# A change to a kernel

A Trainium2 kernel in raw Bass. Each change is traced through the code before it is run; then its result is given, and at the end why.

## The inputs

From the reference program:

~~~python
D_MODEL = 1024
BATCH = 1
SEQ = 1024
DEPTH = 1
GMLP_WIDTH = 512
GMLP_GROUPS = 8
GMLP_HEAD = GMLP_WIDTH // GMLP_GROUPS
CHUNK = 128
S5_WIDTH = 256
S5_GROUP_CH = 16
S5_GROUPS = S5_WIDTH // S5_GROUP_CH
S5_STATE = 64
P_TOTAL = 2 * GMLP_WIDTH + S5_WIDTH + 2 * D_MODEL
N_EXPERTS = 16
CAPACITY_FACTOR = 2
EXPERT_FF = 2048
EPS = 1e-6
HEAD_DIM = 128
HEADS_PER_GROUP = 4
DILATION_GROUPS = ((128, 1), (512, 4), (2048, 16))
N_GROUPS = 3
ATT_WIDTH = HEADS_PER_GROUP * HEAD_DIM
QKV_WIDTH = N_GROUPS * ATT_WIDTH
BAND_BLOCK = 128
LRU_WIDTH = D_MODEL
LRU_BLOCKS = 16
LRU_BLOCK_DIM = LRU_WIDTH // LRU_BLOCKS
CONV_WIDTH = 4
LRU_C = 8.0
N_BRANCHES = 2
NORM_EPS = 1e-6
NEG_INF = -1e30
SPLIT_SIZES = (QKV_WIDTH, QKV_WIDTH, QKV_WIDTH, ATT_WIDTH, LRU_WIDTH, LRU_WIDTH, N_BRANCHES * D_MODEL)
IN_WIDTH = 3 * QKV_WIDTH + ATT_WIDTH + 2 * LRU_WIDTH + N_BRANCHES * D_MODEL
_drawn_inputs = setup_inputs
def setup_inputs(seed=0):
    out = dict(first_inputs(seed))
    for name, value in second_inputs(seed + 1).items():
        if name != "x":
            out[name + "_2"] = value
    return out
def setup_inputs(seed=0):
    import zlib
    import numpy as np
    out = dict(_drawn_inputs(seed))
    spreads = {}
    factors = {'norm1_g': 3.227,
     'b_gate': 8.0,
     'gmlp_ln_g': 6.155,
     'gmlp_ln_b': 5.856,
     's5_lam_re': 200.0,
     's5_lam_im': 24.304,
     's5_log_dt': 79.424,
     's5_b_re': 149.784,
     's5_b_im': 140.304,
     's5_c_re': 172.504,
     's5_c_im': 107.4,
     's5_b_glu': 23.855,
     'norm2_g': 4.029,
     'final_g': 2.755,
     'b_mod_2': 4.299,
     'g_pre_2': 3.155,
     'conv_b_2': 6.723,
     'b_rg_2': 64.0,
     'b_ig_2': 64.0,
     'g_post_2': 11.455}
    for name, (base, spread) in spreads.items():
        noise = np.random.default_rng([zlib.crc32(name.encode()), seed]).standard_normal(out[name].shape)
        drawn = base * np.exp(spread * noise) if base else spread * noise
        out[name] = __import__('jax').numpy.asarray(drawn.astype(out[name].dtype))
    for name, factor in factors.items():
        out[name] = (out[name] * factor).astype(out[name].dtype)
    return out
~~~

## The kernel

This version passes the check below. Parts that the changes do not touch are left out, as marked.

~~~python
from contextlib import ExitStack
import concourse.bass as bass
from concourse import mybir
F32 = mybir.dt.float32
F32R = mybir.dt.float32r
U32 = mybir.dt.uint32
ALU = mybir.AluOpType
ACT = mybir.ActivationFunctionType
AX_X = mybir.AxisListType.X
P = 128
SEQ = 1024
DM = 1024
# ... lines 13 to 21 left out
FF = 2048
CAP = 2 * SEQ // NE
LIST = (HALF + CAP) // 2
EPS = 1e-6
HEADS = 4
ORDER = (1, 4, 8)
HEAD_DIM = 128
NEG = -1e30
TWO_PI = 6.283185307179586
ROUND_MAGIC = 12582912.0
PI_PARTS = (6.28125, 0.0019340515136718750, 1.2556659146030e-06)
I_S, I_U, I_V, I_MERGE, I_WOUT = 0, 2, 6, 10, 30
I_MOD, I_GATEROW, I_ATT = 38, 54, 62
I_PAIR, I_LATE, N_STREAM = 74, 134, 154
N_B, N_A, N_WO = 8, 4, 8
SPLIT_TILES = [i for i in range(I_PAIR) if i >= I_MERGE + 4 and not I_MOD <= i < I_ATT]
FRONT_LOW = [I_S, I_S + 1, I_U, I_U + 1, I_U + 2, I_U + 3, I_V, I_V + 1, I_V + 2, I_V + 3] + [I_MERGE + i for i in range(4)]
FRONT_HIGH = [I_U, I_U + 1, I_V, I_V + 1, I_V + 2, I_V + 3, I_U + 2, I_U + 3] + [I_MERGE + i for i in range(4)]
SPLIT_TILES[SPLIT_TILES.index(I_WOUT) - 2:SPLIT_TILES.index(I_WOUT) + 2] = [I_WOUT + 1, I_WOUT - 2, I_WOUT - 1, I_WOUT]
HIGH_ON_ACT = FRONT_HIGH + [i for i in SPLIT_TILES if I_WOUT + 2 <= i < I_MOD]
def slot_of(i):
    if i < I_U:
        return 4 + i
    if i < I_V:
        return 6 + (i - I_U) % 2
    if i < I_MERGE:
        return i - I_V
    if i < I_WOUT:
        return 12 if i == I_MERGE + 17 else (i - I_MERGE) % 4
    if i < I_MOD:
        return i - I_WOUT
    if i < I_GATEROW:
        return 8 + i - I_MOD if i < I_MOD + 4 else (i - I_MOD - 4) % 8
    if i < I_ATT:
        return 13 + i - I_GATEROW
    return (i - I_ATT) % 4
def loads_in_slot(i):
    return sum(slot_of(j) == slot_of(i) for j in range(i + 1))
def tile_before(i):
    return max((j for j in range(i) if slot_of(j) == slot_of(i)), default=None)
ROUTER_ORDER = [("wout", tt, 0) for tt in range(4)] + [("wout", 0, 1), ("wout", 1, 1)]
ROUTER_ORDER += [("xT", 0, 0), ("xT", 0, 1), ("wout", 2, 1), ("lT", 0), ("xT", 1, 0), ("xT", 1, 1), ("wout", 3, 1), ("lS", 0)]
ROUTER_ORDER += [("lT", 1), ("xT", 2, 0), ("xT", 2, 1), ("xT", 3, 0), ("xT", 3, 1), ("lS", 1), ("lT", 2), ("lT", 3), ("lS", 2)]
ROUTER_ORDER += [("lS", 3), ("wout", 4, 0), ("pT", 0), ("wout", 4, 1), ("wout", 5, 0), ("wout", 5, 1), ("xT", 4, 0), ("xT", 4, 1)]
ROUTER_ORDER += [("wout", 6, 0), ("lT", 4), ("xT", 5, 0), ("xT", 5, 1), ("wout", 6, 1), ("lS", 4), ("lT", 5), ("wout", 7, 0)]
ROUTER_ORDER += [("lS", 5), ("xT", 6, 0), ("xT", 6, 1), ("lT", 6), ("xT", 7, 0), ("wout", 7, 1), ("lS", 6), ("xT", 7, 1)]
ROUTER_ORDER += [("lT", 7), ("lS", 7), ("pT", 1), ("pU", 1)]
WOUT_ORDER = [(tt, 0) for tt in range(4)] + [(tt, 1) for tt in range(4)] + [(tt, h) for tt in range(4, 8) for h in range(2)]
COLS = {}
for _name, _n in (("norm1", 8), ("norm2", 8), ("pre", 8), ("b_gate", 16), ("b_glu", 2), ("b_mod", 16),
                  ("conv_w", 32), ("conv_b", 8), ("b_rg", 8), ("b_ig", 8), ("lam", 8), ("c", 8)):
    COLS[_name] = (sum(n for _, n in COLS.values()), _n)
N_COLS = sum(n for _, n in COLS.values())
def last_fill_of_tile(i):
    if i < I_U:
        return 0, ("s", i, 1)
    if i < I_V:
        return 0, ("u", 2 * (i - I_U) + 1)
    if i < I_MERGE:
        return 0, ("v", 7)
    if i < I_WOUT:
        pair, o = divmod(i - I_MERGE, 5)
        f = 2 * pair
        return 0, (("GA", f, 1), ("GB", f, 1), ("A", f + 1, 1), ("GA", f + 1, 1), ("GB", f + 1, 1))[o]
    if i < I_MOD:
        return 0, ("wout",) + WOUT_ORDER[-1]
    if i < I_GATEROW:
        return 0, ("modrow", (i - I_MOD) // 4)
    if i < I_ATT:
        return 1, ("gaterow", (i - I_GATEROW) // 4)
    return 1, ("V", (i - I_ATT) // 4, 7)
LAST_ORDER = [(0, 0), (1, 0), (0, 1), (1, 1)] + [(tt, h) for tt in range(2, 8) for h in range(2)]
N_LRU_PAIRS, UNITS = 12, 6
PAIRS = [("lg", 0), ("lu", 0), ("lg", 1), ("lu", 1), ("lg", 2), ("lu", 2), ("GB", 0), ("lg", 3), ("lu", 3),
         ("GB", 1), ("GB", 2), ("GB", 3)]
for _u, _fill in enumerate((("gatt", 0), ("gatt", 1), ("GA", 0), ("GA", 1), ("GA", 2), ("GA", 3))):
    PAIRS += [("Q", _u), ("K", _u), _fill]
N_PAIRS = len(PAIRS)
GATES = ("lg", "GB", "GA", "gatt")
GATE_ROW = {"lg": 0, "GB": 8, "GA": 16, "gatt": 24}
GATE_PAIRS = [p for p in range(N_PAIRS) if PAIRS[p][0] in GATES]
# ... lines 103 to 109 stand in the diff
    if i == 3 * fill and p - 1 in GATE_PAIRS:
        events.append(("act", p - 1))
    if i == 2 + 3 * fill and p - 1 in GATE_PAIRS:
        events.append(("spill", p - 1))
    u, name = (p - N_LRU_PAIRS) // 3, PAIRS[p][0]
    if name in "QK" or p >= N_LRU_PAIRS:
        for j, (load, store) in enumerate((((1, 0), (1, 2)), ((1, 4), (1, 6)), ((2, 0), (2, 2)))):
            if 3 * u + j < 16:
                if ((p - N_LRU_PAIRS) % 3, i) == load:
                    events.append(("yload", 3 * u + j))
                if ((p - N_LRU_PAIRS) % 3, i) == store:
                    events.append(("ymul", 3 * u + j))
    return events
def recurrent_events(done):
    found = [(c, o, name) for c in range(8) for name, o in CHANNEL_STEPS if CHANNEL_AT[c] + o == done]
    return [(name, c) for c, o, name in sorted(found, key=lambda x: -x[1])]
def unit_events(u):
    base = N_LRU_PAIRS + 3 * u
    events = []
    for p, first in ((base, 4 if u else 0), (base + 1, 0)):
        for i in range(first, 7):
            events += product_events(p, i)
    q = base + 2
    last = u == UNITS - 1
    events += product_events(q, 0) + [("S", u, 0)] + product_events(q, 1) + [("S", u, 1), ("E", u, 0)]
    ahead = 2 if last else 3
    if not last:
        events += product_events(q, 2)
    for tt in range(NT):
        events.append(("PT", u, tt))
        if tt < NT - 1:
            events.append(("E", u, tt + 1))
        if tt < NT - 2:
            events.append(("S", u, tt + 2))
        if tt < 7 - ahead:
            events += product_events(q, tt + ahead)
        elif not last:
            events += product_events(q + 1, tt - 4)
        elif tt >= 6:
            events.append(("B0", tt - 6))
        events.append(("O", u, tt))
        if last:
            events += [("y", c) for c in {2: (4,), 3: (5, 6), 4: (7,), 5: (0, 1), 6: (2, 3)}.get(tt, ())]
    if last:
        events += [("act", q), ("spill", q)]
    return events
ORDER2 = []
for _p in range(N_LRU_PAIRS):
    for _i in range(7):
        ORDER2 += product_events(_p, _i) + recurrent_events(7 * _p + _i + 1)
for _u in range(UNITS):
    ORDER2 += unit_events(_u)
TURN_ORDER = [("B", 0, 0), ("B", 0, 1), ("B", 1, 0), ("B", 1, 1)]
for _i in range(NT):
    TURN_ORDER += [("OT", _i), ("B", 2 + _i // 2, _i % 2)]
TURN_ORDER += [("B", f, h) for f in (6, 7) for h in range(2)]
A_ORDER = [("A", f, h) for f in range(8) for h in range(2)]
W_HIGH_AT = {3: (0, 1), 4: (2, 3), 5: (4, 5), 6: (6,)}
def tile_end(slot):
    return 16 * sum(slot_of(i) == slot for i in range(I_PAIR))
SLOT_END = 16 * NE * 24 // 12
class Later:
    def __init__(self, sem, base):
        self.sem, self.base = sem, base
    def wait(self, eng, n):
        eng.wait_ge(self.sem, self.base + n)
class Banks:
    def __init__(self, banks, full, drained):
        self.banks, self.full, self.drained = banks, full, drained
        self.number, self.engine, self.nth, self.count, self.place = {}, [], [], {}, []
    def add(self, key, engine, bank=None):
        n = len(self.engine)
        self.number[key] = n
        self.count[engine] = self.count.get(engine, 0) + 1
        self.engine.append(engine)
        self.nth.append(self.count[engine])
        self.place.append(n % 8 if bank is None else bank)
    def bank(self, key):
        return self.banks[self.place[self.number[key]]]
    def wait_full(self, eng, key):
# ... lines 190 to 196 left out
        before = [m for m in range(n) if self.place[m] == self.place[n]]
# ... lines 198 to 259 left out
def list_fills_2(b):
# ... lines 261 to 277 left out
    for ev in ORDER2:
        if ev[0] == "gate":
# ... lines 280 to 294 left out
def build_program(nc, a, out):
    with ExitStack() as ctx:
# ... lines 297 to 377 left out
        root = small[:, 292:292 + 8]
# ... lines 379 to 501 left out
        ubufs = [at(48 * K, 1032), at(48 * K + 1032, 1032)]
        uc, ra, th, ii = [at((8 + i) * K, SEQ) for i in range(4)]
# ... lines 504 to 580 left out
        hT_high_ready = sem("hT_high_ready")
# ... lines 582 to 603 left out
        vn_ready, bnv_ready, bns_ready = sem("vn_ready"), sem("bnv_ready"), sem("bns_ready")
        brB_ready = sem("brB_ready")
# ... lines 606 to 631 left out
        lru_s_ready, uc_ready, lru_to_act, act_to_lru = (sem("lru_s_ready"), sem("uc_ready"), sem("lru_to_act"),
# ... lines 633 to 649 left out
        prod_done, p1_copied, c11_done, post_done = (Later(vn_ready, 8), Later(bnv_ready, 1), Later(bns_ready, 1),
# ... lines 651 to 654 left out
        tap_done, ii_done, yl_near_split = Later(hT_high_ready, 16), Later(xs_high_ready, 2 * NE), Later(scB_ready, 1)
# ... lines 656 to 684 left out
        def wait_split_tile(pe, i):
            if i in FRONT_LOW:
                pe.wait_ge(front_split, FRONT_LOW.index(i) + 1)
            else:
                pe.wait_ge(tile_split, SPLIT_TILES.index(i) + 1)
# ... lines 690 to 692 left out
        def tap(i, c):
            return cols[:, COLS["conv_w"][0] + 8 * i + c:COLS["conv_w"][0] + 8 * i + c + 1]
# ... lines 695 to 698 left out
        def _(sp):
# ... lines 700 to 890 left out
            for event in ORDER2:
                kind = event[0]
                if kind == "prod":
# ... lines 894 to 901 left out
                    if (p, i) == (N_LRU_PAIRS, 0):
                        sp.wait_ge(uc_ready, 8)
# ... lines 904 to 927 left out
                elif kind == "spill":
                    p = event[1]
                    gates_made.wait(sp, GATE_PAIRS.index(p) + 1)
                    row = GATE_ROW[PAIRS[p][0]] + 2 * PAIRS[p][1]
# ... lines 932 to 949 left out
                elif kind == "scan":
# ... lines 951 to 1010 left out
        def _(pool):
            n = [0]
            def step(ins):
                n[0] += 1
                ins.then_inc(pool_step, 1)
                pool.wait_ge(pool_step, n[0])
            def split_tiles(first, end):
                for i in SPLIT_TILES:
                    if first <= i < end:
                        raw = wait_tile(pool, i)
                        if i in HIGH_ON_ACT:
                            pool.wait_ge(tile_high_by_act, HIGH_ON_ACT.index(i) + 1)
                        else:
                            nc.gpsimd.tensor_copy(high_tile(i), raw).then_inc(tile_high_ready, 1)
                            before = SPLIT_TILES[:SPLIT_TILES.index(i) + 1]
# ... lines 1026 to 1165 left out
        def _(pe):
# ... lines 1167 to 1564 left out
            def product(p, i):
# ... lines 1566 to 1571 left out
                if i == 0 and p:
                    c11_done.wait(pe, p)
                if i in (1, 2, 3) and p:
                    post_done.wait(pe, 5 * (p - 1) + (0, 1, 4, 5)[i])
                if i == 4:
                    p1_copied.wait(pe, p + 1)
                if i in (5, 6):
                    post_done.wait(pe, 5 * p + i - 3)
# ... lines 1580 to 1585 left out
            for event in ORDER2:
# ... lines 1587 to 1589 left out
                elif kind == "gate":
                    c = event[1]
                    pe.wait_ge(uc_ready, c + 1)
                    rgig_loaded.wait(pe, 48)
                    for h in range(2):
                        for name, j in (("lr", 0), ("li", 1)):
                            bank = b2.wait_free(pe, (name, c, h))
                            mm(bank[:], rgig[c][:, j, :], uc[:, h * HALF:(h + 1) * HALF],
                               start=True, stop=True).then_inc(full2, 1)
                elif kind == "S":
                    u, tt = event[1:]
                    if tt == 0:
                        post_done.wait(pe, 5 * (N_LRU_PAIRS + 3 * u + 2))
                        c11_done.wait(pe, N_LRU_PAIRS + 3 * u + 2)
# ... lines 1604 to 1632 left out
                elif kind == "B0":
                    late_split.wait(pe, 1)
                    if event[1] == 0:
                        c11_done.wait(pe, N_PAIRS)
                        post_done.wait(pe, 5 * N_PAIRS)
# ... lines 1638 to 1684 left out
        def _(act):
            fn = nc.scalar.activation
            n = [0]
            def step(ins):
                n[0] += 1
                ins.then_inc(act_step, 1)
                act.wait_ge(act_step, n[0])
# ... lines 1692 to 1707 left out
            def first_roots(h):
                act.wait_ge(msq_ready, h + 1)
                fn(root[:, 4 * h:4 * h + 4], msq[:, 4 * h:4 * h + 4], ACT.Sqrt).then_inc(root_ready, 1)
# ... lines 1711 to 1858 left out
            def roots(n_, first, end):
                act.wait_ge(msq2_ready, n_)
                fn(root[:, first:end], msq[:, first:end], ACT.Sqrt).then_inc(root2_ready, 1)
# ... lines 1862 to 1954 left out
            def expert(e, another):
# ... lines 1956 to 1970 left out
                if not another:
                    nc.scalar.activation(root[:, 0:1], ident[:, 0:1], ACT.Sqrt)
# ... lines 1973 to 1992 left out
            for h in range(2):
                for tt in range(4 * h, 4 * h + 4):
# ... lines 1995 to 1999 left out
                    fn(junk(3), xf3[:, tt, :], ACT.Square, accum_out=root[:, tt:tt + 1]).then_inc(f_squares, 1)
# ... lines 2001 to 2034 left out
                if i in (0, 4, 6):
                    w_loaded[p % 2].wait(act, 32 * (p // 2 + 1))
                else:
                    sums_done.wait(act, p + 1)
                n_ = 7 * p + i
                if n_ >= 8:
                    prod_done.wait(act, n_ - 7)
                fn(w_hi[n_ % 8], chunk_raw[p % 2][i], ACT.Copy).then_inc(chunk_high.sem, 1)
            v_stored[0].wait(act, 128)
            for i in range(4):
                chunk_high_part(0, i)
            v_stored[1].wait(act, 128)
            for i in range(4, 7):
                chunk_high_part(0, i)
            gate_row_made.wait(act, 1)
            values_there(2, 0)
            values_there(2, 1)
            def first_quarter(p, bank):
                name, x = PAIRS[p]
                if name in GATES:
                    return temps[p % 2][:, 0], bank[:]
                if name == "lu":
                    return ubufs[0][:, 3:3 + HALF], bank[:]
                r = ORDER[x // 2]
                dst = (Qh if name == "Q" else Kh)[:, 0, :].rearrange("p (r l) -> p r l", r=r)[:, :, 0:HALF // r]
                return dst, bank[:].rearrange("p (l r) -> p r l", r=r)
            for event in ORDER2:
                kind = event[0]
                if kind == "prod":
                    p, i = event[1:]
                    if i == 0:
                        prod_done.wait(act, 7 * p + 1)
                        if p - 2 in GATE_PAIRS:
                            gates_stored[p % 2].wait(act, 32 * stores_before(p))
                        elif p >= 2:
                            post_done.wait(act, 5 * (p - 1))
                        fn(temps[p % 2][:, 0], psum[0][:], ACT.Copy).then_inc(p1_copied.sem, 1)
                    if i == 4:
                        prod_done.wait(act, 7 * p + 5)
                        name, x = PAIRS[p]
                        if name in GATES:
                            post_done.wait(act, 5 * p + 1)
                        elif name == "lu":
                            v_stored[0].wait(act, 192)
                            if x:
                                act.wait_ge(uc_ready, 2 * x - 1)
                        elif x:
                            b2.wait_full(act, ("S", x - 1, NT - 1))
                        else:
                            scanned.wait(act, 8)
                            hs_stored.wait(act, 16 * 8)
                        dst, src = first_quarter(p, psum[0])
                        fn(dst, src, ACT.Copy).then_inc(c11_done.sem, 1)
                    for j in W_HIGH_AT.get(i, ()) if p + 1 < N_PAIRS else ():
                        chunk_high_part(p + 1, j)
                elif kind == "act":
                    p = event[1]
                    post_done.wait(act, 5 * p + 5)
                    c11_done.wait(act, p + 1)
                    func = ACT.Silu if PAIRS[p][0] in ("lg", "gatt") else ACT.Sigmoid
                    for f in range(2):
                        x = temps[p % 2][:, 2 * f:2 * f + 2]
                        last = fn(x, x, func)
                    last.then_inc(gates_made.sem, 1)
                elif kind == "gate":
                    c = event[1]
                    scanned.wait(act, c)
                    for h in range(2):
                        hs = slice(h * HALF, (h + 1) * HALF)
                        bank = b2.wait_full(act, ("lr", c, h))
                        fn(ra[:, hs], bank[:], ACT.Sigmoid, bias=col("b_rg", c)).then_inc(drained2["act"], 1)
                        bank = b2.wait_full(act, ("li", c, h))
                        fn(ii[:, hs], bank[:], ACT.Sigmoid, bias=col("b_ig", c)).then_inc(drained2["act"], 1)
                    b2.wait_drained(act, ("li", c, 1))
                    act.wait_ge(lru_s_ready, 2)
                    if c:
                        hs_stored.wait(act, 16 * c)
                    fn(th, ra, ACT.Tanh, scale=lru_ns[:, c:c + 1])
                    fn(ra, ra, ACT.Exp, scale=lru_s[:, c:c + 1]).then_inc(decay_made.sem, 1)
                elif kind == "mix":
# ... lines 2115 to 2121 stand in the diff
                    c11_done.wait(act, p + 1)
                    if c:
                        act.wait_ge(lru_to_act, c)
                    else:
                        v_stored[1].wait(act, 192)
                    fn(uc, ubufs[c % 2][:, 3:3 + SEQ], ACT.Identity, scale=tap(0, c), bias=col("conv_b", c)).then_inc(
                        tap_done.sem, 1)
                elif kind == "root":
                    c = event[1]
                    act.wait_ge(lru_to_act, c + 1)
                    fn(th, th, ACT.Sqrt).then_inc(act_to_lru, 1)
                elif kind == "E":
                    m_ = NT * event[1] + event[2]
                    nw = 1 + has_previous(event[1] // 2, event[2])
                    act.wait_ge(sm_ready, m_ + 1)
                    for h in range(2):
                        last = fn(SM[m_ % 2][:, h, 0:nw * P], SM[m_ % 2][:, h, 0:nw * P], ACT.Exp,
                                  bias=nmax[:, m_ % 2, h:h + 1], accum_out=Ost[:, m_ % 4, 258 + h:259 + h])
                    last.then_inc(p_ready, 1)
                elif kind == "PT":
                    m_ = NT * event[1] + event[2]
                    nw = 1 + has_previous(event[1] // 2, event[2])
                    bank = b2.wait_full(act, event)
                    if m_ >= 2:
                        b2.wait_full(act, ("O", (m_ - 2) // NT, (m_ - 2) % NT))
                    fn(PTs[m_ % 2][:, 0:nw].rearrange("p a b c -> p (a b c)"), bank[:, 0:2 * nw * P],
                       ACT.Copy).then_inc(drained2["act"], 1)
                elif kind == "O":
                    m_ = NT * event[1] + event[2]
                    bank = b2.wait_full(act, event)
                    fn(Ost[:, m_ % 4, 0:256], bank[:, 0:256], ACT.Copy).then_inc(drained2["act"], 1)
                elif kind == "y":
                    c = event[1]
                    hs_loaded[c // 4].wait(act, 64)
                    fn(halves(yl_hi[:, c]), yl_raw(c), ACT.Copy).then_inc(yl_high_ready, 1)
            act.wait_ge(d_ready, 1)
            fn(dm_.rearrange("p g t a b -> p (g t a b)"), dm_.rearrange("p g t a b -> p (g t a b)"),
               ACT.Exp).then_inc(w_ready, 1)
            for tt in range(NT):
                b2.wait_drained(act, ("OT", tt))
                fn(att_hi[:, :, tt * P:(tt + 1) * P], att[:, :, tt * P:(tt + 1) * P], ACT.Copy).then_inc(att_high_ready, 1)
            def out_tile_high(j):
                out_loaded[j // 4].wait(act, 64)
                fn(out_hi[j // 4][:, j % 4].rearrange("p k n -> p (k n)"), out_raw[j // 4][:, j % 4],
                   ACT.Copy).then_inc(out_high.sem, 1)
            b2.wait_full(act, ("B", 7, 1))
            act.wait_ge(att_split, NT)
            for f in range(8):
                for h in range(2):
                    act.wait_ge(merged2_ready, 2 * f + h + 1)
                    fn(merged2_hi[:, f, h * HALF:(h + 1) * HALF], merged2(f, h), ACT.Copy).then_inc(merged2_high_ready, 1)
                if 2 <= f < 6:
                    out_tile_high(f - 2)
            b2.wait_full(act, ("A", 7, 1))
            for j in range(4, 8):
                out_tile_high(j)
            for n_, (tt, c) in enumerate(WOUT_ORDER):
                bank = b2.wait_full(act, ("wo", tt, c))
                act.wait_ge(squares_done, 16 + n_)
                fn(ojunk[:, c], bank[:], ACT.Square, accum_out=osum[:, 2 * tt + c:2 * tt + c + 1]).then_inc(squares_done, 1)
                if c:
                    act.wait_ge(msq_ready, 2 + tt + 1)
                    fn(root[:, tt:tt + 1], msq[:, tt:tt + 1], ACT.Sqrt).then_inc(root_ready, 1)
        @block.vector
        def _(dve):
            v = nc.vector
            n = [0]
            def step(ins):
                n[0] += 1
                ins.then_inc(dve_step, 1)
                dve.wait_ge(dve_step, n[0])
            def norm_scale(phase, h):
                c = slice(4 * h, 4 * h + 4)
                dve.wait_ge(squares_done, before_squares(phase, h) + 4)
                v.tensor_scalar(msq[:, c], ssum[:, c], 1.0 / DM, EPS, ALU.mult, ALU.add).then_inc(msq_ready, 1)
                dve.wait_ge(root_ready, before_squares(phase, h) // 4 + 1)
                step(v.reciprocal(rinv[:, c], root[:, c]))
            M = [misc[:, 16 * i:16 * i + 16] for i in range(32)]
            tt2, ts, stt = v.tensor_tensor, v.tensor_scalar, v.scalar_tensor_tensor
            lre, lim = M[0], M[1]
# ... lines 2202 to 2207 left out
            step(stt(M[8], M[12], -PI_PARTS[0], M[5], ALU.mult, ALU.add))
            step(stt(M[8], M[12], -PI_PARTS[1], M[8], ALU.mult, ALU.add))
            step(stt(M[8], M[12], -PI_PARTS[2], M[8], ALU.mult, ALU.add))
            step(ts(M[8], M[8], 0.5, 1.5707963, ALU.mult, ALU.min))
            step(ts(M[8], M[8], -1.5707963, None, ALU.max))
            step(stt(M[9], M[8], -1.0, M[8], ALU.mult, ALU.min))
            ts(M[9], M[9], 1.5707964, None, ALU.add).then_inc(s5_to_act, 1)
            def tile_low(i):
                if i < I_U:
                    dve.wait_ge(tile_high_ready, i + 1)
                else:
                    dve.wait_ge(tile_high_by_act, HIGH_ON_ACT.index(i) + 1)
# ... lines 2220 to 2223 left out
            def hT_low(first, end):
                for j in range(first, end):
# ... lines 2226 to 2228 left out
                    stt(hT_lo[:, k, hs], b1.bank(("hT", j))[:], col("norm1", k), hT_hi[:, k, hs].bitcast(F32), ALU.mult,
# ... lines 2230 to 2232 left out
            step(stt(M[13], sh, 2.0, ch, ALU.mult, ALU.mult))
            step(stt(M[14], sh, -2.0, sh, ALU.mult, ALU.mult))
            step(ts(M[15], M[14], 1.0, None, ALU.add))
            step(stt(M[16], ea, 1.0, th_, ALU.add, ALU.mult))
# ... lines 2237 to 2245 left out
            step(stt(tA[:, 0:DM], x1[3], 1.0, x1[3], ALU.mult, ALU.mult, accum_out=ssum[:, 3:4]))
# ... lines 2247 to 2254 left out
            step(v.reciprocal(rinv[:, 0:4], root[:, 0:4]))
# ... lines 2256 to 2335 left out
            def output_table(ri, d):
# ... lines 2337 to 2346 left out
                if ri:
                    step(stt(C_.rearrange("p m n c -> p (m n c)"), C_.rearrange("p m n c -> p (m n c)"), -1.0,
# ... lines 2349 to 2409 left out
            for q in range(4):
                last = stt(bsB[:, q], bank[:, q * P:(q + 1) * P], ln_b[:, q:q + 1], bsB[:, q], ALU.mult, ALU.add)
            last.then_inc(drained1["dve"], 1)
            b1.wait_drained(dve, ("zb", 0))
            for n_ in range(8):
# ... lines 2415 to 2418 left out
                step(stt(zt.rearrange("p (a b) -> p a b", a=4), bank[:].rearrange("p (a b) -> p a b", a=4), ln_g[:, q:q + 1],
# ... lines 2420 to 2434 left out
            def merge_b(f, h):
# ... lines 2436 to 2438 left out
                gate = (mt if f else mt0)[:, 2 * h + 1, :]
                tt2(gate, bank[:], gate, ALU.mult).then_inc(drained1["dve"], 1)
                b1.wait_drained(dve, ("B", f, h))
                tt2(m_, m_, gate, ALU.add).then_inc(merged_ready, 1)
# ... lines 2443 to 2492 left out
            def inverse_roots(n_, first, end):
                dve.wait_ge(root2_ready, n_)
                v.reciprocal(rinv[:, first:end], root[:, first:end]).then_inc(rinv2_ready, 1)
# ... lines 2496 to 2556 left out
            step(stt(junk7, x, 1.0, x, ALU.mult, ALU.mult, accum_out=sq7))
# ... lines 2558 to 2568 left out
            stt(shifts[0:NE, :], gif[0][0:NE, :], float(CAP - HALF), places[0:NE, :], ALU.add,
# ... lines 2570 to 2597 left out
            def moved(e):
                return stt(found, places, codeT[:, e:e + 1], table_banks[e // 4][:, e % 4 * CAP:(e % 4 + 1) * CAP],
# ... lines 2600 to 2603 left out
            stt(idx_gather, codeT[:, 0:1], float(HALF - CAP), moveT[:, 0:1], ALU.add, ALU.add).then_inc(idx_ready, 1)
# ... lines 2605 to 2613 left out
            step(stt(idxT[:, 0:NE], codeT, float(HALF - CAP), moveT, ALU.add, ALU.add))
            stt(idx_last, codeT[:, NE - 1:NE], float(HALF - CAP), moveT[:, NE - 1:NE], ALU.add, ALU.add)
# ... lines 2616 to 2619 left out
            def turned_rows_low(banks, j, high):
                dve.wait_ge(xs_high_ready, high)
                for t in range(4):
                    last = stt(xsT_lo[:, 4 * j + t, :], banks[j][:, t * P:(t + 1) * P], col("norm2", 4 * j + t),
# ... lines 2624 to 2634 left out
            stt(scale, scale, 1.0, cols[:, COLS["pre"][0]:COLS["pre"][0] + 8], ALU.add, ALU.mult).then_inc(mod_ready, 1)
# ... lines 2636 to 2670 left out
            for h in range(2):
                hs = slice(h * HALF, (h + 1) * HALF)
                dve.wait_ge(last_high_ready, h + 1)
                stt(last_lo[:, hs], psum[6 + h][:], g_cur, last_hi[:, hs].bitcast(F32), ALU.mult,
# ... lines 2675 to 2692 left out
            def final_scales(h):
# ... lines 2694 to 2697 left out
                stt(q_[:, 1, c], root[:, c], 1.0 / DM, q_[:, 1, c], ALU.mult, ALU.add).then_inc(f_msq, 1)
# ... lines 2699 to 2722 left out
            step(stt(mask_pair, parity, NEG, mask_cur, ALU.mult, ALU.min))
            b2.wait_drained(dve, ("gaterow", 1))
            dve.wait_ge(rows_loaded, 16)
            step(tt2(GATE, GATE, rowrep[:, 0, :], ALU.add))
            tt2(GATE, GATE, rowrep[:, 1, :], ALU.mult).then_inc(gate_row_made.sem, 1)
            lam = cols[:, COLS["lam"][0]:COLS["lam"][0] + 8]
            L = [at(LT + 8 * i, 8) for i in range(6)]
            step(ts(L[0], lam, -1.0, None, ALU.mult))
            step(tt2(lru_s, lam, L[0], ALU.min))
            v.tensor_copy(L[5], lru_s).then_inc(lru_s_ready, 1)
            def joined(i, hi, lo):
                step(tt2(t_raw[i], hi.bitcast(F32), lo.bitcast(F32), ALU.add))
            first, second = slice(0, HALF), slice(HALF, SEQ)
            dve.wait_ge(xf_stored, 16 * NT)
            joined(2, hT2_hi[:, 0:4, second], hT2_lo[:, 0:4, second])
            joined(0, hT2_hi[:, 0:4, first], hT2_lo[:, 0:4, first])
            joined(1, hT2_hi[:, 4:8, second], hT2_lo[:, 4:8, second])
            joined(3, hT2_hi[:, 4:8, first], hT2_lo[:, 4:8, first])
            tt2(t_raw[0], t_raw[2], t_raw[0], ALU.subtract).then_inc(t_ready.sem, 1)
            t_ready.wait(dve, 1)
            tt2(t_raw[2], t_raw[1], t_raw[2], ALU.subtract).then_inc(t_ready.sem, 1)
            t_ready.wait(dve, 2)
            tt2(t_raw[1], t_raw[1], t_raw[0], ALU.subtract).then_inc(t_ready.sem, 1)
            t_ready.wait(dve, 3)
            tt2(t_raw[3], t_raw[3], t_raw[1], ALU.subtract).then_inc(t_ready.sem, 1)
            t_ready.wait(dve, 4)
            for n_, j in enumerate((0, 2, 1, 3)):
                t_high_ready.wait(dve, n_ + 1)
                tt2(t_lo[j], t_raw[j], t_hi[j].bitcast(F32), ALU.subtract).then_inc(t_split.sem, 1)
            dve.wait_ge(act_to_lru, 1)
            step(ts(L[1], lru_s, 2.0, None, ALU.add))
            step(v.reciprocal(L[1], L[1]))
            step(tt2(L[1], L[1], lru_s, ALU.mult))
            step(tt2(L[2], L[1], L[1], ALU.mult))
            step(ts(L[3], L[2], 1.0 / 17, 1.0 / 15, ALU.mult, ALU.add))
            for k in (13, 11, 9, 7, 5, 3, 1):
                step(tt2(L[3], L[3], L[2], ALU.mult))
                step(ts(L[3], L[3], 1.0 / k, None, ALU.add))
            step(tt2(L[3], L[3], L[1], ALU.mult))
            step(ts(L[0], L[0], 0.0, None, ALU.max))
            step(stt(L[3], L[3], 2.0, L[0], ALU.mult, ALU.add))
            step(ts(lru_ns, L[3], 8.0, None, ALU.mult))
            ts(lru_s, L[3], -8.0, None, ALU.mult).then_inc(lru_s_ready, 1)
            def quarter(p, j, x, bank):
                name, i = PAIRS[p]
                f, h = j // 2, j % 2
                if name in GATES:
                    return temps[p % 2][:, j], x, bank[:]
                if name == "lu":
                    return ubufs[f][:, 3 + h * HALF:3 + (h + 1) * HALF], x, bank[:]
                r = ORDER[i // 2]
                dst = (Qh if name == "Q" else Kh)[:, f, :].rearrange("p (r l) -> p r l", r=r)
                return (dst[:, :, h * HALF // r:(h + 1) * HALF // r], x.rearrange("p (l r) -> p r l", r=r),
                        bank[:].rearrange("p (l r) -> p r l", r=r))
            for event in ORDER2:
                kind = event[0]
                if kind == "prod":
                    p, i = event[1:]
                    if i in (0, 4):
                        continue
                    prod_done.wait(dve, 7 * p + i + 1)
                    u2, v5 = temps[p % 2][:, 2], temps[p % 2][:, 3]
                    if i == 1:
                        p1_copied.wait(dve, p + 1)
                        tt2(u2, psum[1][:], temps[p % 2][:, 0], ALU.add).then_inc(post_done.sem, 1)
                        post_done.wait(dve, 5 * p + 1)
                    elif i == 2:
                        tt2(v5, psum[2][:], u2, ALU.add).then_inc(post_done.sem, 1)
                        post_done.wait(dve, 5 * p + 2)
                    else:
                        name, x = PAIRS[p]
                        if i == 3 and name == "lu" and x == 0:
                            v_stored[0].wait(dve, 192)
                            step(v.memset(ubufs[0][:, 0:3], 0.0))
                            step(v.memset(ubufs[1][:, 0:3], 0.0))
                        if i == 3 and name in "QK":
                            if x:
                                b2.wait_full(dve, ("S", x - 1, NT - 1))
                            else:
                                hs_stored.wait(dve, 16 * 8)
                        if i == 5 and p >= N_LRU_PAIRS and name in GATES:
                            y_stored.wait(dve, 16 * min(16, 3 * ((p - N_LRU_PAIRS) // 3) + 3))
# ... lines 2805 to 2821 stand in the diff
                elif kind == "gated":
                    c = event[1]
# ... lines 2824 to 2834 stand in the diff
                    m_ = NT * u + tt
                    nw = 1 + has_previous(u // 2, tt)
                    if m_ >= 2:
                        b2.wait_full(dve, ("PT", (m_ - 2) // NT, (m_ - 2) % NT))
                    bank = b2.wait_full(dve, event)
                    mask = mask_both if nw == 2 else (mask_pair if u >= 4 else mask_cur)
                    sm = SM[m_ % 2][:, :, 0:nw * P]
                    stt(sm, bank[:, 0:2 * nw * P].rearrange("p (h k) -> p h k", h=2), HEAD_DIM ** -0.5,
                        mask.unsqueeze(1).to_broadcast([P, 2, nw * P]), ALU.mult, ALU.add).then_inc(drained2["dve"], 1)
                    b2.wait_drained(dve, event)
                    if m_ >= 4:
                        dve.wait_ge(o_stored[m_ % 4], 16 * (m_ // 4))
                    row_max = Ost[:, m_ % 4, 256:258]
                    step(v.tensor_reduce(row_max, sm, AX_X, ALU.max))
                    ts(nmax[:, m_ % 2, :], row_max, -1.0, None, ALU.mult).then_inc(sm_ready, 1)
                elif kind == "ymul":
                    j = event[1]
                    u = j // 3
                    y_loaded.wait(dve, 32 * (j + 1))
                    tt2(temps[u % 2][:, 1], temps[u % 2][:, 1], temps[1 - u % 2][:, 1], ALU.mult).then_inc(yl_made.sem, 1)
                elif kind == "y" and event[1] < 4:
                    c = event[1]
                    dve.wait_ge(yl_high_ready, c + 5)
                    tt2(yl_lo(c), yl_raw(c), halves(yl_hi[:, c]).bitcast(F32), ALU.subtract).then_inc(yl_near_split.sem, 1)
            def other_branch(f, h):
                bank = b2.wait_full(dve, ("B", f, h))
                gb_loaded[(f > 2) + (f > 3)].wait(dve, (48, 16, 64)[(f > 2) + (f > 3)])
                tt2(merged2(f, h), bank[:], merged2(f, h), ALU.mult).then_inc(drained2["dve"], 1)
            other_branch(0, 0)
            dve.wait_ge(stats_loaded, 16 * UNITS)
            most = al[:, :, :, :, 0:2]
            step(tt2(mx_, most[:, 0], most[:, 1], ALU.max))
            step(tt2(mx_, mx_, most[:, 2], ALU.max))
            for g in range(3):
                last = tt2(dm_[:, g], most[:, g], mx_, ALU.subtract)
            last.then_inc(d_ready, 1)
            dve.wait_ge(w_ready, 1)
            for g in range(3):
                last = tt2(wl_[:, g], dm_[:, g], al[:, g, :, :, 2:4], ALU.mult)
            step(last)
            step(tt2(dn_, wl_[:, 0], wl_[:, 1], ALU.add))
            step(tt2(dn_, dn_, wl_[:, 2], ALU.add))
            step(v.reciprocal(dn_, dn_))
            for g in range(3):
                last = tt2(dm_[:, g], dm_[:, g], dn_, ALU.mult)
            step(last)
            def combine(tt):
                dve.wait_ge(comb_loaded[tt % 4], 32 * (tt // 4 + 1))
                for g in range(3):
                    o = Oin[tt % 4][:, g].rearrange("p b (h d) -> p (b h) d", h=2)
                    weight = dm_[:, g, tt].rearrange("p b h -> p (b h)")
                    last = tt2(o, o, weight.unsqueeze(2).to_broadcast([P, HEADS, HEAD_DIM]), ALU.mult)
                step(last)
                o = Oin[tt % 4]
                step(tt2(o[:, 0], o[:, 0], o[:, 1], ALU.add))
                tt2(o[:, 0], o[:, 0], o[:, 2], ALU.add).then_inc(O_scaled, 1)
            combine(0)
            other_branch(0, 1)
            combine(1)
            sga_loaded.wait(dve, 64)
            for key in TURN_ORDER[2:]:
                if key[0] == "B":
                    other_branch(key[1], key[2])
                    continue
                tt = key[1]
                bank = b2.wait_full(dve, key)
                dve.sem_inc(comb_used, 1)
                ts_ = slice(tt * P, (tt + 1) * P)
                tt2(att[:, :, ts_], bank[:].rearrange("p (h t) -> p h t", h=HEADS), sga[:, :, ts_],
                    ALU.mult).then_inc(drained2["dve"], 1)
                if tt + 2 < NT:
                    combine(tt + 2)
            def merged2_low(n_):
                f, h = n_ // 2, n_ % 2
                dve.wait_ge(merged2_high_ready, n_ + 1)
                tt2(merged2_low_part(f, h), merged2(f, h), merged2_hi[:, f, h * HALF:(h + 1) * HALF].bitcast(F32),
                    ALU.subtract).then_inc(merged2_split, 1)
            for n_, key in enumerate(A_ORDER):
                f, h = key[1:]
                bank = b2.wait_full(dve, key)
                ga_loaded[f % 2].wait(dve, 16 * (f // 2 + 1))
                gate = mt2[f % 2][:, h * HALF:(h + 1) * HALF]
                tt2(gate, bank[:], gate, ALU.mult).then_inc(drained2["dve"], 1)
                b2.wait_drained(dve, key)
                b2.wait_drained(dve, ("B", f, h))
                tt2(merged2(f, h), merged2(f, h), gate, ALU.add).then_inc(merged2_ready, 1)
# ... lines 2921 to 2923 left out
            for n_, (tt, c) in enumerate(WOUT_ORDER):
# ... lines 2925 to 2934 left out
                stt(m_, s1, 1.0 / DM, m_, ALU.mult, ALU.add).then_inc(msq_ready, 1)
                dve.wait_ge(root_ready, 2 + tt + 1)
                step(v.reciprocal(rinv[:, tt:tt + 1], root[:, tt:tt + 1]))
                dve.wait_ge(x_moved[tt], 80)
                b2.wait_drained(dve, ("wo", tt, 1))
                stt(xf4[tt], oS[tt % 4], rinv[:, tt:tt + 1], xf4[tt], ALU.mult, ALU.add).then_inc(out_ready, 1)
def _layouts(inputs):
# ... lines 2942 to 2967 left out
    first = {"lg": gl0, "lu": u0, "GB": m0 + 8, "GA": m0, "gatt": gt0, "Q": q0, "K": k0}
    for name, i in PAIRS:
# ... lines 2970 to 3024 left out
~~~

## The check

Each version is built for the chip and then run in the instruction-level simulator with its race detector on. The run must end, and the outputs must be finite and agree with the reference within bounds. A version can fail by a data race, a semaphore race, a deadlock, NaN or inf, wrong values, a read of memory that it has not written, or a refusal by the build. The simulator fills memory that was never written with NaN and refuses most reads of bytes that still belong to an earlier tile.

## Change 1, to the kernel above

~~~diff
--- before.py
+++ after.py
@@ -103,7 +103,8 @@
 def stores_before(p):
     return sum(q % 2 == p % 2 for q in GATE_PAIRS if q < p)
 CHANNEL_AT = (14, 22, 30, 38, 46, 54, 63, 71)
-CHANNEL_STEPS = (("conv", 0), ("gate", 5), ("mix", 7), ("gated", 8), ("root", 9), ("scan", 10))
+CHANNEL_STEPS = (("tap0", 0), ("tap1", 1), ("tap2", 2), ("tap3", 3), ("gate", 5), ("mix", 7), ("gated", 8), ("root", 9),
+                 ("gatedin", 11), ("scan", 12))
 def product_events(p, i):
     events = [("prod", p, i)]
     fill = p > N_LRU_PAIRS
@@ -2115,7 +2116,7 @@
                     decay_made.wait(act, event[1] + 1)
                     ii_done.wait(act, event[1] + 1)
                     fn(uc, ra, ACT.Square).then_inc(act_to_lru, 1)
-                elif kind == "conv":
+                elif kind == "tap0":
                     c = event[1]
                     p = PAIRS.index(("lu", c // 2))
                     post_done.wait(act, 5 * p + 5)
@@ -2805,17 +2806,16 @@
                         j, bank = {3: (3, 3), 5: (1, 2), 6: (2, 3)}[i]
                         dst, x_, y_ = quarter(p, j, v5 if i == 3 else u2, psum[bank])
                         tt2(dst, y_, x_, ALU.add).then_inc(post_done.sem, 1)
-                elif kind == "conv":
-                    c = event[1]
-                    p = PAIRS.index(("lu", c // 2))
-                    post_done.wait(dve, 5 * p + 5)
-                    c11_done.wait(dve, p + 1)
-                    tap_done.wait(dve, c + 1)
-                    x = ubufs[c % 2]
-                    for i in (1, 2):
-                        step(stt(uc, x[:, 3 - i:3 - i + SEQ], tap(i, c), uc, ALU.mult, ALU.add))
-                    stt(uc, x[:, 0:SEQ], tap(3, c), uc, ALU.mult, ALU.add).then_inc(uc_ready, 1)
-                    dve.wait_ge(uc_ready, c + 1)
+                elif kind in ("tap1", "tap2", "tap3"):
+                    c, i = event[1], int(kind[3])
+                    if i == 1:
+                        tap_done.wait(dve, c + 1)
+                    tap_made = stt(uc, ubufs[c % 2][:, 3 - i:3 - i + SEQ], tap(i, c), uc, ALU.mult, ALU.add)
+                    if i < 3:
+                        step(tap_made)
+                    else:
+                        tap_made.then_inc(uc_ready, 1)
+                        dve.wait_ge(uc_ready, c + 1)
                 elif kind == "mix":
                     b2.wait_drained(dve, ("li", event[1], 1))
                     tt2(ii, ii, uc, ALU.mult).then_inc(ii_done.sem, 1)
@@ -2824,11 +2824,13 @@
                     dve.wait_ge(act_to_lru, 1 + 2 * c + 1)
                     stt(th, uc, 1.0, th, ALU.add, ALU.mult).then_inc(lru_to_act, 1)
                     dve.wait_ge(lru_to_act, c + 1)
-                elif kind == "scan":
+                elif kind == "gatedin":
                     c = event[1]
                     dve.wait_ge(act_to_lru, 1 + 2 * c + 2)
                     ii_done.wait(dve, c + 1)
                     step(tt2(ii, ii, th, ALU.mult))
+                elif kind == "scan":
+                    c = event[1]
                     v.tensor_tensor_scan(th, ra, ii, 0.0, ALU.mult, ALU.add).then_inc(scanned.sem, 1)
                 elif kind == "S":
                     u, tt = event[1:]
~~~

### Trace

1. The diff, hunk by hunk.
 - `CHANNEL_STEPS`: `conv` becomes `tap0` to `tap3` at offsets 0, 1, 2, 3. `gate`, `mix`, `gated` and `root` keep 5, 7, 8, 9. `gatedin` is new at 11 and `scan` moves from 10 to 12.
 - ACT: the branch `conv` is renamed `tap0`. It reads `ubufs[c % 2]`, writes `uc` and increments `tap_done`.
 - DVE: the three multiply-adds that ran in one event become three events, touching `uc`, `ubufs`, `tap_done`, `dve_step`, `uc_ready`. The waits on `post_done` and `c11_done` go away there.
 - DVE: the old `scan` splits into `gatedin` (`ii`, `th`) and `scan` (`th`, `ra`, `ii`, `scanned`).

2. Placing the events. `ORDER2 += product_events(_p, _i) + recurrent_events(7 * _p + _i + 1)` puts product (p, i) first and then the steps with `CHANNEL_AT[c] + o == done`, larger offset first. Channel 0 has taps at done 14, 15, 16, 17, gate 19, mix 21, gated 22, root 23, gatedin 25, scan 26. Channel 1 has taps at 22 to 25. Channel 3 has taps at 38 to 41. Channel 7 has taps at 71 to 74 and scan at 83. The front loop reaches done 84 (12 pairs of 7), so no event is dropped.

3. Does the overlap of channels spoil `uc`? At done 22 `("gated", 0)` comes before `("tap0", 1)`. ACT holds `tap0` with `act.wait_ge(lru_to_act, c)`, which the gated instruction increments after its read of `uc`. Square wrote `uc` earlier on ACT, and DVE's gated step waited for it through `act_to_lru`. The events `root`, `gatedin` and `scan` use only `th`, `ra`, `ii`. So `uc` is free when channel 1 begins.

4. Are `th`, `ra`, `ii` kept until the later scan? Channel 0 scans at done 26 and channel 1 has its gate at 27. ACT's gate begins with `scanned.wait(act, c)`. That closes it, and the tightest spacing (8) still leaves 13 against 12. `act_to_lru` is still counted as 1 + 2c + 1 and 1 + 2c + 2, in the order Square then Sqrt.

5. The removed DVE waits. `tap1` waits `tap_done` at c + 1, and ACT's `tap0` itself waits `post_done` at 5p + 5 and `c11_done` at p + 1 before its increment, so the same facts reach DVE through `tap_done`. Each middle tap is wrapped in `step`, which waits for its completion, so the chain on `uc` is ordered. The last tap increments `uc_ready` and waits it. Nothing is lost for the values being read first.

6. Who next writes `ubufs`? The pairs `("lu", x)` are p = 1, 3, 5, 8. For `lu`, DVE writes j = 3 at i = 3, j = 1 at i = 5, j = 2 at i = 6, and ACT writes j = 0 at i = 4. With `f, h = j // 2, j % 2`, j = 3 goes to `ubufs[1][:, 515:1027]`, j = 1 to `ubufs[0]`'s second half, j = 2 to `ubufs[1]`'s first half. Question: are all readers of the old channels finished by then?
 - ACT's write at i = 4 has `act.wait_ge(uc_ready, 2 * x - 1)`: for x = 1, 2, 3 that is 1, 3, 5, meaning channels 0, 2, 4, whose last taps are at done 17, 33, 49. `ubufs[0]` is protected, and no wait is circular because those taps come before the i = 4 events at done 26, 40, 61.
 - The DVE write at i = 3 has no wait on any tap; it relies on DVE's program order.

7. Channel 1 by hand. Pair 3 has n = 21 to 27, done 22 to 28. `tap0` is after (3, 0), `tap1` after (3, 1), `tap2` after (3, 2), and `tap3` after (3, 3), at done 25. The DVE product event (3, 3) precedes `tap3` and writes `ubufs[1][:, 515:1027]` with the data of pair `("lu", 1)`, which is for channel 3. Then `tap3` reads `ubufs[1][:, 0:1024]`. Columns 515 to 1023 now belong to another channel, so `uc` of channel 1 is wrong in its second half. The old code had all of channel 1's taps at done 22, before (3, 3). That fault is finite and independent of timing.

8. Channel 3 by hand. Pair 5 has n = 35 to 41, done 36 to 42. `tap0` of channel 3 is at done 38, after (5, 2). `tap1` is at 39, after (5, 3). DVE's sequence is: `gated` of channel 2, product (5, 3), then `tap1` with its `tap_done` wait at 4. So the write of `ubufs[1][:, 515:1027]` in (5, 3) is issued before DVE has waited for ACT's `tap0`, which reads `ubufs[1][:, 3:1027]`. Formerly the `conv` event at 38 waited `tap_done` ahead of (5, 3).

9. Does another chain order that pair? DVE's (5, 3) waits `prod_done` at 39, from PE. PE's (5, 3) waits `post_done` at 25, raised by DVE. ACT's contribution to PE is `p1_copied` and `c11_done` of earlier events, the drains of earlier channels' `lr` and `li` banks that PE's `gate` waits for in `wait_free`, and the weight chunks of pair 5, made by `chunk_high_part(p + 1, j)` during pair 4, all ahead of `tap0` on ACT. ACT's next `p1_copied` or `c11_done` after `tap0` is at (5, 4). Lines 1566 to 1571 of PE's product are left out and cannot be judged. ACT's `tap0` of channel 3 only becomes free when `lru_to_act` reaches 3, which DVE raises in `gated` directly before (5, 3), so both accesses become ready nearly together. The big-picture page of the Trainium skill says engines run in parallel and synchronize only through semaphores, and calls unsynchronized access to the same memory a hazard. No printed semaphore orders these two.

10. Other pairs. For pair 8 (done 57 to 63), channel 5 has taps at 54 to 57, all before (8, 3) at 60. Channels 6 and 7 read the last `lu` data, which has no later `lu` pair. For pair 5, `tap1`, `tap2` and `tap3` of channel 3 at 39, 40, 41 also read the overwritten half, but the first half (i = 6, done 42) is written after them.

11. Does anything stop the program before this? PE's gate at offset 5 waits `uc_ready` at c + 1, set at offset 3. SP waits `uc_ready` at 8 only at pair 12, after done 74. No circular wait appears, and the new operands are the same SBUF slices as before.

12. Weighing. Two faults share one cause: taps 1 to 3 of odd channels now fall behind the next `lu` product's i = 3 write. Wrong values in channels 1 and 3 are certain, yet values are compared only when the run ends. The unordered ACT read and DVE write of `ubufs[1]` at channel 3 is met inside the run by the race detector. The forecast is a data race there, with wrong values as the fallback.

Verdict before the run: it fails with a data race (chance of passing: 2 in 100).

### Result

The version failed with a data race.

~~~text
RaceCondition: Single-core race (core 0)
WRITE(buffer141) without proper synchronization with prior op READ(buffer141) which is Activation instruction #1098, but this WRITE is only synchronized with Activation instructions through #1097.
Prior Instruction I-12802 : ACT Activation wait:S[lru_to_act]>=3 out=[dt.float32@buffer142_set:[[1024, 128], [1, 1024]]] in=[dt.float32@buffer141_set+3:[[1032, 128], [1, 1024]], dt.float32@buffer2_set+221:[[400, 128], [1, 1]], dt.float32@buffer2_set+189:[[400, 128], [1, 1]], 0] func=ActivationFunctionType.Identity  update:S[hT_high_ready]++1
Current Instruction I-15948 : DVE TensorTensor wait:S[vn_ready]>=47 out=[dt.float32@buffer141_set+515:[[1032, 128], [1, 512]]] in=[dt.float32@bank3_set:[[512, 128], [1, 512]], dt.float32@buffer139_set+3584:[[8192, 128], [1, 512]]] op=AluOpType.add  update:S[brB_ready]++1
~~~

## Trying a fix

Steps 7 and 8 found this. ACT #1098 (`lru_to_act`>=3) is channel 3's `tap0`; the DVE write, `vn_ready`>=47 (8 + 39), is product (5, 3). `CHANNEL_AT` must finish odd channels' taps before (3, 3) and (5, 3): start by 21 and 35, with channel 2 no earlier than 28.

~~~diff
--- before.py
+++ after.py
@@ -103,5 +103,5 @@
 def stores_before(p):
     return sum(q % 2 == p % 2 for q in GATE_PAIRS if q < p)
-CHANNEL_AT = (14, 22, 30, 38, 46, 54, 63, 71)
+CHANNEL_AT = (14, 21, 28, 35, 46, 54, 63, 71)
 CHANNEL_STEPS = (("tap0", 0), ("tap1", 1), ("tap2", 2), ("tap3", 3), ("gate", 5), ("mix", 7), ("gated", 8), ("root", 9),
                  ("gatedin", 11), ("scan", 12))
~~~

Channel 1's taps end at 24, before (3, 3) at 25; channel 3's end at 38, before (5, 3) at 39, after DVE's `tap_done` wait. Spacing 7 is tight: `mix` precedes the next `tap0`, `gated` precedes `tap1`, and `scan` precedes `gate` by the sort. DVE skips products 22, 29 and 36, so `gated` cannot wait on a later ACT event. The remaining risk is a deadlock or bank conflict through left-out SP or PE lines. Chance of passing: 87 in 100.

The patched version passed the check.

The run confirms that the new starts pass the whole check; it was not run on a chip. The patch cures the fault by order: a wait on `tap_done` before the i = 3 write could hold that write until ACT's read is done, but would leave the values wrong, since DVE's later taps would still read the new data. It keeps all four taps and the `gatedin` split. It gives up the one-product gap between `scan` and the next channel's `gate` for channels 0 to 2. Channels 1 and 3 were not tested apart.

## Why change 1 failed

The Trainium skill's big-picture page lets engines run in parallel unless a semaphore holds them, and calls unsynced concurrent access a real hazard, which matters on a chip too. DVE's write at i = 3 waits on no tap; before the change, `conv` waited `tap_done` and finished all its taps ahead of it. The values' rule is DVE's program order: a channel's last tap has to precede the write of the next pair's data.

The trace in hindsight. Steps 8 and 9 decided it: they name the read and the write that the message reports, and find no printed wait between them.

Step 12 is false where it says "taps 1 to 3 of odd channels now fall behind". Recounted, channel 1 has only `tap3` behind (3, 3), both at done 25, with `tap2` at 24. Channel 3 has all three behind. Channels 5 and 7 have none.

Step 9 left PE's omitted lines open; the message settles that no order came from there.

The second fault, wrong values in channels 1 and 3 (steps 7 and 10), was not reported by the first run, which ended before the values were compared. The patched version lacks it, since those channels' last taps are at 24 and 38, before the writes at 25 and 39, and its values passed.

To carry over. When one event of a static order is split into several, recount where each wait and each last read now falls against the next writer of the buffer, especially a writer on the same engine that carried no wait and relied on program order.
